# A change to a kernel

A Trainium2 kernel in Tile. Each change is traced through the code before it is run; then its result is given, and at the end why.

## The inputs

From the reference program:

~~~python
D_MODEL = 1024
BATCH = 1
SEQ = 2048
DEPTH = 2
HEAD_DIM = 64
GRID_W = 64
NQ_A = 4
NKV_A = 2
NQ_B = 4
NKV_B = 2
NH_C = 4
NQ_D = 4
NKV_D = 2
DIFF_DIM = HEAD_DIM // 2
BRANCH_W = 4 * HEAD_DIM
D_MIX = 4 * BRANCH_W
D_IN = (2 * NQ_A + 2 * NKV_A) * HEAD_DIM + (2 * NQ_B + 2 * NKV_B) * HEAD_DIM + 4 * NH_C * HEAD_DIM + (2 * NQ_D + 2 * NKV_D) * 2 * DIFF_DIM
Q_BLOCK = 128
WINDOW = 128
NA_KH = 8
NA_KW = 16
ROPE_THETA = 10000.0
EPS = 1e-6
NEG_INF = -1e30
kernel_name = "hybrid_parallel_heads_encoder"
_drawn_inputs = setup_inputs
def setup_inputs(seed: int = 0) -> dict:
    key = jax.random.key(seed)
    ks = jax.random.split(key, 14)
    f32 = jnp.float32
    nrm = lambda k, shp: jax.random.normal(k, shp, dtype=f32)
    return {
        "x": nrm(ks[0], (BATCH, SEQ, D_MODEL)),
        "norm_g": 1.0 + 0.02 * nrm(ks[1], (DEPTH, D_MODEL)),
        "w_in": nrm(ks[2], (DEPTH, D_MODEL, D_IN)) * D_MODEL ** -0.5,
        "w_out": nrm(ks[3], (DEPTH, D_MIX, D_MODEL)) * D_MIX ** -0.5,
        "qn_a": 1.0 + 0.02 * nrm(ks[4], (DEPTH, HEAD_DIM)),
        "kn_a": 1.0 + 0.02 * nrm(ks[5], (DEPTH, HEAD_DIM)),
        "sink_b": 0.5 * nrm(ks[6], (DEPTH, NQ_B)),
        "rpb_c": 0.1 * nrm(ks[7], (DEPTH, NH_C, 2 * NA_KH - 1, 2 * NA_KW - 1)),
        "lam_q1": 0.1 * nrm(ks[8], (DEPTH, DIFF_DIM)),
        "lam_k1": 0.1 * nrm(ks[9], (DEPTH, DIFF_DIM)),
        "lam_q2": 0.1 * nrm(ks[10], (DEPTH, DIFF_DIM)),
        "lam_k2": 0.1 * nrm(ks[11], (DEPTH, DIFF_DIM)),
        "subln_d": 1.0 + 0.02 * nrm(ks[12], (DEPTH, 2 * DIFF_DIM)),
        "final_g": 1.0 + 0.02 * nrm(ks[13], (D_MODEL,)),
    }
def setup_inputs(seed=0):
    import zlib
    import numpy as np
    out = dict(_drawn_inputs(seed))
    spreads = {}
    factors = {'norm_g': 4.137,
     'qn_a': 8.0,
     'kn_a': 8.0,
     'sink_b': 8.0,
     'rpb_c': 8.0,
     'lam_k1': 4.473,
     'subln_d': 8.0,
     'final_g': 2.742}
    for name, (base, spread) in spreads.items():
        noise = np.random.default_rng([zlib.crc32(name.encode()), seed]).standard_normal(out[name].shape)
        drawn = base * np.exp(spread * noise) if base else spread * noise
        out[name] = __import__('jax').numpy.asarray(drawn.astype(out[name].dtype))
    for name, factor in factors.items():
        out[name] = (out[name] * factor).astype(out[name].dtype)
    return out
~~~

## The kernel

This version passes the check below. Parts that the changes do not touch are left out, as marked.

~~~python
import math
from itertools import cycle
from contextlib import ExitStack
import numpy as np
import concourse.bass as bass
import concourse.tile as tile
from concourse import mybir
from concourse._compat import with_exitstack
from concourse.masks import make_identity
F32 = mybir.dt.float32
F32R = mybir.dt.float32r
ACTF = mybir.ActivationFunctionType
ALU = mybir.AluOpType
AX = mybir.AxisListType
PSUM = bass.MemoryType.PSUM
DRAM = bass.MemoryType.DRAM
S = 2048
# ... lines 18 to 23 left out
GAP2 = 2
GAP3 = 0
KQ = 5
EVB = 3
EVC = 3
MS0 = 2
WPT = 13
WOU = 360
KA0 = 16
FR2 = 12.2
# ... lines 34 to 45 left out
def rope_table():
# ... lines 47 to 54 left out
    cc, sc = cs(t % 64, 32)
    cb, sb = cs(t, 64)
# ... lines 57 to 63 left out
def trunk_kernel(ctx, tc, x, norm_g, w_in, w_out, qn_a, kn_a, sink_b, rpb_c, lam_q1, lam_k1, lam_q2, lam_k2,
                 subln_d, final_g, rope, bmask, out, depth=DEPTH):
    nc = tc.nc
    V, A, G, PE = nc.vector, nc.scalar, nc.gpsimd, nc.tensor
    const = ctx.enter_context(tc.tile_pool(name="const", bufs=1, reuse_waits="tile"))
    lay = ctx.enter_context(tc.tile_pool(name="lay", bufs=1, reuse_waits="tile"))
    big = ctx.enter_context(tc.tile_pool(name="big", bufs=10, reuse_waits="tile"))
    big2 = ctx.enter_context(tc.tile_pool(name="big2", bufs=2, reuse_waits="tile"))
    dr = ctx.enter_context(tc.tile_pool(name="dr", bufs=1, space=DRAM))
    idr = const.tile([128, 128], F32R, name="idr")
    with tc.tile_pool(name="idp", bufs=1) as idp:
# ... lines 75 to 159 left out
    def out_proj(l, mx_d, mid=None):
        last = l == depth - 1
        with tc.tile_pool(name="ost", bufs=2, reuse_waits="tile") as ost, tc.tile_pool(name="xp", bufs=2, reuse_waits="tile") as xp, \
                tc.tile_pool(name="os", bufs=4, reuse_waits="tile") as osm, tc.tile_pool(name="ms", bufs=2, reuse_waits="tile") as msp, \
                tc.tile_pool(name="yps", bufs=4, space=PSUM, reuse_waits="tile") as yps:
# ... lines 165 to 215 left out
    wo_tiles, ms_first = [], []
# ... lines 217 to 225 left out
    for l in range(depth):
# ... lines 227 to 258 left out
        ks_d = {(g, b): dr.tile([128, 4, 256 if g == "C" else 128], F32, name=f"ks{g}{l}_{b}") for g in "ABC" for b in range(4)}
# ... lines 260 to 265 left out
        def load_w(wp, st, k, c0, w, act=False, s=None, wt=None):
            if s is None:
                s = st.tile([128, w], F32, tag="st", name="wst")
            nc.sync.dma_start(out=s, in_=w_in[l, k * 128:(k + 1) * 128, c0:c0 + w])
            if wt is None:
                wt = wp.tile([128, 2, w], F32R, tag="w", name="wt")
# ... lines 272 to 278 left out
        def in_proj_k(z, h, wk, k):
            kc = slice(k * 128, (k + 1) * 128)
            PE.matmul(z, lhsT=h[:, 0, kc], rhs=wk[:, 0, :], start=(k == 0), stop=False)
            yield
            PE.matmul(z, lhsT=h[:, 0, kc], rhs=wk[:, 1, :], start=False, stop=False)
            yield
            PE.matmul(z, lhsT=h[:, 1, kc], rhs=wk[:, 0, :], start=False, stop=(k == KD - 1))
# ... lines 286 to 307 left out
        dvx = ExitStack()
        dv = dvx.enter_context(tc.tile_pool(name="dv", bufs=2, reuse_waits="tile"))
        with tc.tile_pool(name="wd", bufs=16, reuse_waits="tile") as wp, tc.tile_pool(name="st", bufs=3, reuse_waits="tile") as st:
            ws = []
            def load_wd():
                stage = []
                if l == 0:
                    for _ in range(2):
                        b = big.tile([128, 5, 384], F32, tag="b", name="wst0")
                        stage += [b[:, i, :] for i in range(5)]
                for c in range(2):
                    ws.append([load_w(wp, st, k, OFF_D + 384 * c, 384, l == 0 and k % 2 == 0, stage.pop(0) if stage else None)
# ... lines 320 to 322 left out
            p1 = ExitStack()
            xtp = p1.enter_context(tc.tile_pool(name="xt", bufs=2, reuse_waits="tile"))
            xh = p1.enter_context(tc.tile_pool(name="xh", bufs=2, reuse_waits="tile"))
            zp = p1.enter_context(tc.tile_pool(name="zd", bufs=2, reuse_waits="tile"))
            zps = p1.enter_context(tc.tile_pool(name="zps", bufs=4, space=PSUM, reuse_waits="tile"))
            tps = p1.enter_context(tc.tile_pool(name="tps", bufs=4, space=PSUM, reuse_waits="tile"))
            vd = big.tile([128, NT, 128], F32, tag="b", name="vd")
            for c in range(2):
                kd0.append(big2.tile([128, S], F32R, tag="b", name="kd0"))
            def x_tile(t):
                xt = xtp.tile([128, D], F32R if l else F32, tag="x", name="xt")
                nc.sync.dma_start(out=xt.bitcast(F32) if l else xt, in_=xres[t])
                h = make_ht(l, t, xt, big if t < HALF else xh, tps, zp)
# ... lines 336 to 345 left out
            def d_post(t, z1, z2):
                rs = rstd[l][:, t:t + 1]
                zq = zp.tile([128, 384], F32, tag="zq", name="zq")
                A.activation(zq, z1, ACTF.Copy, scale=rs)
                zg = zp.tile([128, 256], F32, tag="zg", name="zg")
                V.tensor_scalar(vd[:, t, :], z2[:, 0:128], rs, 0.0, op0=ALU.mult, op1=ALU.add)
                A.activation(zg, z2[:, 128:384], ACTF.Copy, scale=rs)
                gs = zp.tile([128, 2, 128], F32, tag="gs", name="gs")
                gate(zp, zg, gs.rearrange("p a b -> p (a b)"))
# ... lines 355 to 357 left out
                cos, sin = load_rope(zp, t, 256, 32)
                r1, r2 = rope_parts(zp, zq.rearrange("p (h w) -> p h w", h=12), 12, 32, 1, cos, sin)
                qk = zp.tile([128, 12, 32], F32, tag="qk", name="qk")
                G.tensor_tensor(qk, r1, r2, op=ALU.add)
                sp = zp.tile([128, 4, 4, 32], F32R, tag="sp", name="sp")
# ... lines 363 to 367 left out
            def d_stack(t, qk, sp):
                ts = slice(t * 128, (t + 1) * 128)
                p = tps.tile([128, 512], F32, tag="t", name="qT")
                for i in range(2):
                    PE.transpose(p[:, i * 128:(i + 1) * 128], qk[:, 4 * i:4 * i + 4, :].rearrange("p a b -> p (a b)"), idn)
                qt = zp.tile([128, 2, 2, 128], F32R, tag="qt", name="qt")
# ... lines 374 to 379 left out
                p = tps.tile([128, 512], F32, tag="t", name="kT")
# ... lines 381 to 384 left out
                k1 = zp.tile([128, 256], F32R, tag="k1", name="k1")
# ... lines 386 to 389 left out
            for t in range(NT):
                h = hs.pop(t)
                if t == WPT:
                    wb = big.tile([128, 4, 2, 256], F32R, tag="b", name="wb")
                    for k in range(4):
                        s = st.tile([128, 384], F32, tag="st", name="wst")
                        wpre.append(load_w(wp, st, k, OFF_A, 256, True, s[:, 0:256], wb[:, k]))
# ... lines 397 to 399 left out
                for c in range(2):
                    z = zps.tile([128, 384], F32, tag="z", name="z")
                    for k in range(KD):
                        for _ in in_proj_k(z, h, ws[c][k], k):
                            pass
                    zs.append(z)
                cur = d_post(t, *zs)
                if prev is not None:
# ... lines 408 to 410 left out
            p1.close()
        with tc.tile_pool(name="sm", bufs=6, reuse_waits="tile") as sm, \
                tc.tile_pool(name="ov", bufs=2, reuse_waits="tile") as ov, tc.tile_pool(name="pp", bufs=2, reuse_waits="tile") as pp, \
                tc.tile_pool(name="sps", bufs=3, space=PSUM, reuse_waits="tile") as sps, tc.tile_pool(name="ops", bufs=1, space=PSUM, reuse_waits="tile") as ops, \
                tc.tile_pool(name="tps2", bufs=2, space=PSUM, reuse_waits="tile") as tps:
            later = []
            ev = [0]
            vt, kt = {}, {}
            tpool = cycle([tps])
            def evac(dst, src, mode):
                ev[0] += 1
                if mode and ev[0] % mode == 0:
# ... lines 423 to 433 left out
            def flush():
                while later:
                    later.pop(0)[1]()
            def dense_scores(q_list, k_ap, scale, nscale, zacc, p):
                mx = sm.tile([128, 4], F32, tag="mx", name="mx")
                for j in range(4):
                    s = sps.tile([128, 512], F32, tag="s", name="S")
                    c = j * 512
                    for i, q in enumerate(q_list):
                        PE.matmul(s, lhsT=q, rhs=k_ap[:, c:c + 512], start=(i == 0), stop=(i == len(q_list) - 1))
                    V.tensor_scalar(p[:, c:c + 512], s, 1.0, None, op0=ALU.mult, op1=ALU.max, accum_out=mx[:, j:j + 1])
                    tick()
                    if j < 3:
                        yield
                nm = sm.tile([128, 1], F32, tag="nm", name="nm")
                jk = sm.tile([128, 4], F32, tag="jk", name="jk")
                V.tensor_scalar(jk, mx, nscale, None, op0=ALU.mult, op1=ALU.min, accum_out=nm)
                A.activation(p, p, ACTF.Exp, bias=nm, scale=scale, accum_out=zacc)
            def dense_front(u, i):
                p, c = u["p"], slice(i * 256, (i + 1) * 256)
                tp = next(tpool).tile([128, 512], F32, tag="t", name="PTp")
                for h in range(2):
                    for a in range(2):
                        j = i * 2 + a
                        PE.transpose(tp[:, (h * 2 + a) * 128:(h * 2 + a + 1) * 128], p[:, h, j * 128:(j + 1) * 128], idn)
                evac(p[:, :, c], tp.rearrange("p (h k) -> p h k", h=2), u["ev"])
            def dense_back(u):
                js = range(NT) if u["fixed"] else range(NT - 1, -1, -1)
                for n, j in enumerate(js):
                    a = j % 2
                    PE.matmul(u["o"][a * 64:(a + 1) * 64, 0:256], lhsT=u["v"](0, j), rhs=u["p"][:, :, j * 128:(j + 1) * 128],
                              start=(n < 2), stop=(n >= NT - 2))
            def small_front(u, i):
# ... lines 467 to 473 stand in the diff
                        PE.transpose(tp[0:kw, (a * 2 + h) * 128:(a * 2 + h + 1) * 128], ws[h][:, j * kw:(j + 1) * kw], idn)
                w = len(js) * 256
                evac(u["pt"][0:kw, i * 512:i * 512 + w], tp[0:kw, 0:w], u["ev"])
            def small_back(u):
                n, kw = u["n"], u.get("kw", 128)
                for j in range(n):
                    for h in range(2):
                        PE.matmul(u["o"][h * 64:(h + 1) * 64, u["oc"]:u["oc"] + 128], lhsT=u["v"](h, j),
                                  rhs=u["pt"][0:kw, (j * 2 + h) * 128:(j * 2 + h + 1) * 128], start=(j == 0), stop=(j == n - 1))
# ... lines 483 to 486 left out
            def finish2(gg, os, t, fb, o, fp=None, cm=None):
                tp = o if fp is None else fp()[:, 0:128]
                PE.transpose(tp, gg.rearrange("p a b -> p (a b)"), idn)
                if cm is None:
                    m = ov.tile([128, 128], F32, tag="m", name="mix")
                    V.tensor_tensor(m, tp, os, op=ALU.mult)
                    nc.sync.dma_start(out=mx_d[t][:, fb, :], in_=m)
                else:
                    rg, ch = divmod(t, 2)
                    if ch == 0:
                        cm[fb] = cm["pool"].tile([128, 4, 2, 32], F32, tag=f"mc{fb}", name="mixc")
                    m = cm[fb]
                    V.tensor_tensor(m[:, :, ch, :], tp.rearrange("p (r c) -> p r c", r=4), os.rearrange("p (r c) -> p r c", r=4), op=ALU.mult)
                    if ch == 1:
                        for k in range(2):
                            nc.sync.dma_start(out=mx_d[2 * rg + k][:, fb, :], in_=m[:, 2 * k:2 * k + 2, :, :].rearrange("p r x c -> p (r x c)"))
            def take_o(u):
                os = ov.tile([128, 128], F32, tag="os", name="os", bufs=4)
                o = u["o"]
                if u["par"]:
# ... lines 507 to 510 left out
                else:
                    A.copy(os, o[:, u["oc"]:u["oc"] + 128])
                return os
            def fin_plain(u):
                os = take_o(u)
                gg = finish(u["g"], u["rz"])
                for _ in range(u["fd"]):
                    yield
                finish2(gg, os, u["t"], u["fb"], u["o"][:, 256 + u["oc"]:384 + u["oc"]], None, u.get("cm"))
            def fin_d(u):
# ... lines 521 to 528 stand in the diff
                s2 = sm.tile([128, 2], F32, tag="s2", name="s2")
                V.tensor_tensor(s2, tp[:, 0:2], rz2, op=ALU.mult)
                V.tensor_tensor(s2, s2, rz2, op=ALU.mult)
# ... lines 532 to 540 stand in the diff
                V.reciprocal(rz, zt)
                V.tensor_scalar(rz, rz, 0.5, 0.0, op0=ALU.mult, op1=ALU.add)
                return rz
            def load_gate(g, t, i):
                gt = ov.tile([128, 128], F32, tag="gt", name="gt", bufs=7)
                if g == "C":
                    rg, ch = divmod(t, 2)
                    src = bass.AP(tensor=gc_d.tensor, offset=gc_d.offset + (256 * rg + 32 * ch) * 256 + i * 128,
                                  ap=[[16384, 4], [256, 32], [1, 128]])
                    nc.sync.dma_start(out=gt, in_=src)
                else:
                    nc.sync.dma_start(out=gt, in_=(gd_d[t] if g == "D" else gs_d[g, t])[:, i, :])
                return gt
# ... lines 554 to 561 stand in the diff
                for g in groups:
                    ends.append((ends[-1] if ends else 0) + sum(u["ns"] for u in g))
                def s_all():
                    for g in groups:
                        for u in g:
                            for _ in u["s"](u):
                                cnt[0] += 1
                                yield
                sg = s_all()
                fa = 0.0
                def fillers(n):
                    nonlocal fa
# ... lines 574 to 576 left out
                    adv(fill, k)
# ... lines 578 to 581 left out
                def slot(target):
                    fin_all()
                    n = max(0, math.ceil(target - 1e-6) - cnt[0])
                    for _ in range(n):
                        next(sg, None)
                        fillers(f_rate / n)
                    if n == 0:
                        fillers(f_rate)
                while cnt[0] < ends[0]:
                    next(sg)
# ... lines 592 to 597 stand in the diff
                    while cnt[0] < ends[k]:
                        next(sg)
                    flush()
# ... lines 601 to 609 stand in the diff
                    flush()
                    for u in g:
                        u["get_o"](u)
                    for u in g:
                        u["back"](u)
                    for u in g:
                        fins.append(u["fin"](u))
                while fins:
                    fin_all()
                    fillers(f_rate)
            def own_o(u):
                u["o"] = ops.tile([128, 512], F32, tag="o", name="O")
            def d_scores(u):
                kv, t = u["kv"], u["t"]
                q = u["qp"].tile([128, 4, 128], F32R, tag="qd", name="qd")
                for c in range(2):
                    nc.sync.dma_start(out=q[c * 64:(c + 1) * 64, :, :].bitcast(F32).rearrange("p m q -> p (m q)"),
                                      in_=qd_d[t][kv].rearrange("a d m q -> (a d) (m q)"))
                u["g"] = load_gate("D", t, kv)
                u["p"] = pp.tile([128, 2, S], F32, tag="p", name="P")
                u["rz"] = sm.tile([128, 2], F32, tag="rz2", name="rz2")
                for g in range(2):
                    zt = sm.tile([128, 2], F32, tag="zt", name="zt")
                    p1 = u["p1"].tile([128, S], F32, tag="p1", name="P1")
                    for c in range(2):
                        yield from dense_scores([q[:, g * 2 + c, :]], u["k"](c), SC32, -SC32, zt[:, c:c + 1], p1 if c else u["p"][:, g, :])
                        if c == 0:
                            yield
                    def comb(p0=u["p"][:, g, :], p1=p1, zt=zt, g=g):
                        rz = sm.tile([128, 2], F32, tag="rz", name="rz")
                        V.reciprocal(rz, zt)
                        V.tensor_copy(u["rz"][:, g:g + 1], rz[:, 0:1])
                        cf = sm.tile([128, 1], F32, tag="cf", name="cf")
                        V.scalar_tensor_tensor(cf, zt[:, 0:1], nlam, rz[:, 1:2], op0=ALU.mult, op1=ALU.mult)
# ... lines 644 to 651 stand in the diff
                    ss = sm.tile([128, H], F32, tag="ss6", name="ss6")
                    V.tensor_reduce(ss, sq, axis=AX.X, op=ALU.add)
                    return rsqrt(sm, ss, H, 1.0 / 64, "a")
                def rope_ab(grp, t, z3):
                    if grp == "A":
                        cos, sin = load_rope(zp, t, 0, 64)
                        return rope_parts(zp, z3, z3.shape[1], 64, 2, cos, sin)
                    cos, sin = load_rope(zp, t, 128, 64)
                    return rope_parts(zp, z3, z3.shape[1], 64, 1, cos, sin)
                def q_chunk(grp, t, z):
                    rs = rstd[l][:, t:t + 1]
                    zq = zp.tile([128, 256], F32, tag="zq", name="zq")
# ... lines 664 to 670 left out
                    qs = zp.tile([128, 4, 64], F32, tag="qs", name="qs", bufs=3)
# ... lines 672 to 674 left out
                def q_store(grp, t, qs):
                    p = zps.tile([128, 256], F32, tag="z", name="qT")
                    for i in range(2):
                        PE.transpose(p[:, i * 128:(i + 1) * 128], qs[:, i * 128:(i + 1) * 128], idn)
                    qt = zp.tile([128, 2, 2, 128], F32R, tag="qt", name="qt")
# ... lines 680 to 685 left out
                def kv_chunk(grp, t, z):
                    rs = rstd[l][:, t:t + 1]
                    zq = zp.tile([128, 256], F32, tag="zq", name="zkv")
                    A.activation(zq, z, ACTF.Copy, scale=rs)
                    nc.sync.dma_start(out=vs_d[grp][:, t, :], in_=zq[:, 128:256])
                    ks = zp.tile([128, 2, 64], F32, tag="ks", name="ks")
# ... lines 692 to 699 left out
                def g_chunk(grp, t, z):
                    rs = rstd[l][:, t:t + 1]
                    zg = zp.tile([128, 256], F32, tag="zq", name="zg")
                    A.activation(zg, z, ACTF.Copy, scale=rs)
                    gs = zp.tile([128, 2, 128], F32, tag="gs", name="gs")
                    gate(zp, zg, gs.rearrange("p a b -> p (a b)"))
                    nc.sync.dma_start(out=gc_d[t * 128:(t + 1) * 128, :].rearrange("p (a b) -> p a b", a=2) if grp == "C" else gs_d[grp, t],
                                      in_=gs)
                def cq_chunk(grp, t, z):
                    rs = rstd[l][:, t:t + 1]
                    qs = zp.tile([128, 4, 64], F32, tag="qs", name="qs", bufs=3)
# ... lines 711 to 713 left out
                def qc_store(t, qs):
                    p = zps.tile([128, 256], F32, tag="z", name="qT")
                    for i in range(2):
                        PE.transpose(p[:, i * 128:(i + 1) * 128], qs[:, i * 128:(i + 1) * 128], idn)
                    if t % 2 == 0:
                        qcp[0] = zp.tile([128, 2, 2, 2, 4, 32], F32R, tag="qc", name="qc", bufs=1)
                    r0 = (t % 2) * 2
                    qt = qcp[0]
                    for x in range(2):
                        px = p.rearrange("p (k r x c) -> p x k r c", k=2, r=2, x=2)[:, x]
                        hi, lo = qt[:, x, :, 0, r0:r0 + 2, :], qt[:, x, :, 1, r0:r0 + 2, :]
                        A.copy(hi, px)
                        V.tensor_tensor(lo, px, hi.bitcast(F32), op=ALU.subtract)
# ... lines 727 to 730 left out
                def ck_chunk(grp, t, z):
                    zv = zp.tile([128, 256], F32, tag="zq", name="zv")
                    A.activation(zv, z, ACTF.Copy, scale=rstd[l][:, t:t + 1])
                    nc.sync.dma_start(out=ks_d["C", t // 4][:, t % 4, :], in_=zv)
                def cv_chunk(grp, t, z):
                    zv = zp.tile([128, 256], F32, tag="zq", name="zv")
# ... lines 737 to 741 left out
                for g, off in (("A", OFF_A), ("B", OFF_B)):
                    ab += [(g, off, q_chunk), (g, off + 256, kv_chunk), (g, off + 512, g_chunk)]
                cc = [("C", OFF_C, cq_chunk), ("C", OFF_C + 256, ck_chunk), ("C", OFF_C + 512, cv_chunk), ("C", OFF_C + 768, g_chunk)]
                order = [ab[0], cc[1], ab[1], cc[2], ab[3], cc[0], ab[4], ab[2], ab[5], cc[3]]
                plan = [(c, range(h * HALF, h * HALF + HALF)) for h in range(2) for c in order]
                pend_all = []
                def build_ka0():
                    k0 = big.tile([128, S], F32R, tag="b", name="kA0")
                    kt["A"] = [k0]
                    for b in range(8):
                        kl = zp.tile([128, 2, 64], F32R, tag="kl", name="kl0")
                        nc.sync.dma_start(out=kl.bitcast(F32), in_=ks_d["A", b // 2][:, (b % 2) * 2:(b % 2) * 2 + 2, 0:64])
                        yield
                        p = zps.tile([128, 256], F32, tag="z", name="kT0")
# ... lines 756 to 760 left out
                        yield
                side = build_ka0()
                def filler():
# ... lines 764 to 768 left out
                    pend = pend_all
# ... lines 770 to 772 left out
                    wcur = wpre + [load_w(wp, st, k, plan[0][0][1], 256) for k in range(len(wpre), KD)]
                    for i, ((grp, c0, post), tiles) in enumerate(plan):
                        nxt = plan[i + 1] if i + 1 < len(plan) else None
                        wnext = []
                        if i == 6:
                            build_rep(l, bbp)
                        for n, t in enumerate(tiles):
                            lastt = n == len(tiles) - 1
                            if t not in resident:
                                h = big.tile([128, 2, D], F32R, tag="b", name="ht2")
# ... lines 783 to 785 left out
                            z = zps.tile([128, 256], F32, tag="z", name="z")
                            for k in range(KD):
                                for _ in in_proj_k(z, h, wcur[k], k):
                                    yield
                                if k == KQ and len(pend) > 1:
                                    pend.pop(0)()
                                if k == 2 and i >= KA0:
                                    next(side, None)
                                if lastt and nxt and len(wnext) < KD:
                                    wnext.append(load_w(wp, st, len(wnext), nxt[0][1], 256))
                                yield
                            pend.append(post(grp, t, z) or (lambda: None))
                            if nxt and t not in nxt[1]:
                                resident.pop(t)
                                m = nxt[1][n] if len(nxt[1]) == len(tiles) else None
                                if m is not None and m not in resident:
                                    h = big.tile([128, 2, D], F32R, tag="b", name="ht2")
                                    nc.sync.dma_start(out=h.bitcast(F32), in_=ht_d[l, m])
                                    resident[m] = h
                            progress[0] += 1
# ... lines 806 to 812 stand in the diff
                            if (kv, c) not in kds:
                                k_ = big2.tile([128, S], F32R, tag="b", name="kdt")
                                nc.sync.dma_start(out=k_.bitcast(F32), in_=kd_d[0][:, c, :])
                                kds[kv, c] = k_
# ... lines 817 to 835 stand in the diff
                vt[g] = v
            def load_vc(rg):
                w0, nr = c_window(rg)
                v = big.tile([128, 2, 4, 256], F32, tag="b", name="vc")
                for ch in range(2):
                    nc.sync.dma_start(out=v[0:120, ch, 0:nr // 3, :], in_=vc_d[ch, w0:w0 + nr].rearrange("(j r) c e -> (r c) j e", r=3))
                return v
            def k_load(ql, g, b):
                kls = []
                for pr in range(2 if g == "C" else 1):
                    kl = ql.tile([128, 4, 128], F32R, tag="kl", name="kl")
                    nc.sync.dma_start(out=kl.bitcast(F32), in_=ks_d[g, b][:, :, pr * 128:(pr + 1) * 128])
                    kls.append((pr, kl))
                return kls
            def k_build(g, b, kls):
                c = slice(b * 512, (b + 1) * 512)
                for pr, kl in kls:
                    p = tps.tile([128, 512], F32, tag="t", name="kT")
                    for i in range(4):
                        transpose_raw(p[:, i * 128:(i + 1) * 128], kl[:, i, :])
                    if g != "A":
                        k0 = kt[g][2 * pr]
                        A.copy(k0[0:64, c], p[0:64, :])
                        V.tensor_tensor(k0[64:128, c], p[0:64, :], k0[0:64, c].bitcast(F32), op=ALU.subtract)
                    k1 = kt[g][2 * pr + 1]
                    A.copy(k1[64:128, c], p[64:128, :])
                    V.tensor_tensor(k1[0:64, c], p[64:128, :], k1[64:128, c].bitcast(F32), op=ALU.subtract)
            def q_batch(qst, g, t, h0, n):
                x = "A" if g == "A" else "X"
                q = qst.tile([128, n * 256], F32R, tag="q" + x, name="q", bufs=3 if g == "A" else 2)
                for hh in range(2):
                    nc.sync.dma_start(out=q[hh * 64:(hh + 1) * 64, :].bitcast(F32),
                                      in_=qc_d[t // 2][:, t % 2].rearrange("d h k a q -> d (h k a q)") if g == "C" else
                                      qs_d[g, t][:, h0:h0 + n].rearrange("d m a q -> d (m a q)"))
                if g == "C":
                    qv = q.rearrange("p (h k a q) -> p h k a q", h=2, k=2, a=2)
                    return [[qv[:, m % 2, m // 2, a, :] for m in range(4)] for a in range(2)]
                qv = q.rearrange("p (m a q) -> p m a q", a=2, q=128)
                return [[qv[:, m, a, :] for m in range(n)] for a in range(2)]
            def a_scores(u):
                kv, t = u["kv"], u["t"]
                u["pre"]()
                qh, qlo = u["q"]()
                u["g"] = load_gate("A", t, kv)
                zt = sm.tile([128, 2], F32, tag="zt", name="zt")
                u["p"] = pp.tile([128, 2, S], F32, tag="p", name="P")
                for g in range(2):
                    yield from dense_scores([qh[g], qlo[g]], kt["A"][kv], rr_a[:, t, kv * 2 + g:kv * 2 + g + 1],
                                            nrr_a[:, t, kv * 2 + g:kv * 2 + g + 1], zt[:, g:g + 1], u["p"][:, g, :])
                    if g == 0:
                        yield
                u["rz"] = half_recip(zt)
                yield
            def b_scores(u):
                kv, t = u["kv"], u["t"]
                qh, qlo = u["q"]()
                u["g"] = load_gate("B", t, kv)
                j0, j1 = max(t - 1, 0), min(t + 2, NT)
# ... lines 894 to 900 stand in the diff
                    PE.matmul(s[:, 0:n], lhsT=qh[h], rhs=kt["B"][kv][:, j0 * 128:j1 * 128], start=True, stop=False)
                    PE.matmul(s[:, 0:n], lhsT=qlo[h], rhs=kt["B"][kv][:, j0 * 128:j1 * 128], start=False, stop=True)
                    V.tensor_tensor_reduce(out=p[:, g, 0:n], in0=s[:, 0:n], in1=bm[:, mo:mo + n], scale=1.0, scalar=-3e38,
                                           op0=ALU.add, op1=ALU.max, accum_out=mx[:, g:g + 1])
                    if g == 0:
                        yield
                nm = sm.tile([128, 2], F32, tag="nm2", name="nm2")
                V.scalar_tensor_tensor(nm, mx, -SC64, nsnk[:, kv * 2:kv * 2 + 2], op0=ALU.mult, op1=ALU.min)
                es = sm.tile([128, 2], F32, tag="es", name="es")
                V.tensor_tensor(es, snk[:, kv * 2:kv * 2 + 2], nm, op=ALU.add)
                A.activation(es, es, ACTF.Exp)
                zt = sm.tile([128, 2], F32, tag="ztb", name="ztb")
                for g in range(2):
                    A.activation(p[:, g, 0:n], p[:, g, 0:n], ACTF.Exp, bias=nm[:, g:g + 1], scale=SC64, accum_out=zt[:, g:g + 1])
# ... lines 915 to 918 left out
                u["v"] = lambda h, j: vt["B"][:, j0 + j, kv * 64:(kv + 1) * 64]
                yield
            def c_scores(u):
                pr, t = u["kv"], u["t"]
                rg, ch = divmod(t, 2)
                u["pre"]()
                qh, qlo = u["q"]()
                u["g"] = load_gate("C", t, pr)
                w0, nr = c_window(rg)
# ... lines 928 to 934 stand in the diff
                    s = sps.tile([128, 512], F32, tag="s", name="Sc")
                    for i, qq in enumerate((qh, qlo)):
                        PE.matmul(s[:, 0:n].rearrange("p (r c) -> p r c", c=40), lhsT=qq[h], rhs=kc, start=(i == 0), stop=(i == 1))
                    V.tensor_tensor_reduce(out=p[:, g, 0:n], in0=s[:, 0:n], in1=bias[:, h, :], scale=1.0, scalar=-3e38,
                                           op0=ALU.add, op1=ALU.max, accum_out=mx[:, g:g + 1])
                    if g == 0:
                        yield
                nm = sm.tile([128, 2], F32, tag="nm2", name="nm2")
                V.tensor_scalar(nm, mx, -SC64, 0.0, op0=ALU.mult, op1=ALU.add)
                zt = sm.tile([128, 2], F32, tag="ztb", name="ztb")
                for g in range(2):
                    A.activation(p[:, g, 0:n], p[:, g, 0:n], ACTF.Exp, bias=nm[:, g:g + 1], scale=SC64, accum_out=zt[:, g:g + 1])
# ... lines 947 to 949 left out
                u["v"] = lambda h, j: vc[0:120, ch, j, (pr * 2 + h) * 64:(pr * 2 + h + 1) * 64]
                yield
            def a_unit(kv, t, q, pre):
                return dict(kv=kv, t=t, s=a_scores, par=True, ev=EVA1 if kv else EV3, ns=8, nv=8, fin=fin_plain, fb=kv, q=q, pre=pre,
                            front=dense_front, back=dense_back, get_o=own_o, oc=0, fixed=True, fd=4,
# ... lines 955 to 981 stand in the diff
                        builds.extend((g, b, [e]) for e in kls)
                    if t < NT:
                        g = "BC"[ps]
                        nk = None
                        if ps == 0 and t % 4 == 2 and t < 14:
                            nk = "B", t // 4 + 1
# ... lines 988 to 1003 stand in the diff
                            load_bias(l, edge[3], 7, 1)
                        if ps == 1 and t == 2:
                            bint[0] = big2.tile([128, 4, 512], F32, tag="b", name="bint0")[:, :, 0:480]
                            load_bias(l, bint[0], 3, 0)
                        if ps == 0 and t == 8:
                            edge[1] = bint[1][:, :, 0:360]
# ... lines 1010 to 1018 stand in the diff
                    rg, ch = divmod(t, 2)
                    if ch == 0 and pr == 0:
                        cc_["v"] = load_vc(rg)
# ... lines 1022 to 1050 stand in the diff
_INS = ['x', 'norm_g', 'w_in', 'w_out', 'qn_a', 'kn_a', 'sink_b', 'rpb_c', 'lam_q1', 'lam_k1', 'lam_q2', 'lam_k2',
        'subln_d', 'final_g', 'rope', 'bmask']
_OUTS = [((1, 2048, 1024), 'float32')]
def constants():
    return {"rope": rope_table(), "bmask": b_mask()}
def kernel(**inputs):
# ... lines 1057 to 1059 left out
    from concourse import mybir as _mybir
    from concourse.bass_utils import run_bass_kernel_spmd as _run
    inputs = dict(inputs, **constants())
    nc = _bacc.Bacc("TRN2", target_bir_lowering=False, num_devices=1)
    arrays, args = {}, []
    for name in _INS:
        a = _np.ascontiguousarray(inputs[name])
        arrays[f"in_{name}_dram"] = a
        args.append(nc.dram_tensor(f"in_{name}_dram", a.shape, _mybir.dt.from_np(a.dtype), kind="ExternalInput").ap())
    for i, (shape, dtype) in enumerate(_OUTS):
        dt = _mybir.dt.from_np(_np.dtype(dtype))
        args.append(nc.dram_tensor(f"out_{i}_dram", shape, dt, kind="ExternalOutput").ap())
# ... lines 1072 to 1076 left out
~~~

## The check

Each version is built for the chip and then run in the instruction-level simulator with its race detector on. The run must end, and the outputs must be finite and agree with the reference within bounds. A version can fail by a data race, a semaphore race, a deadlock, NaN or inf, wrong values, a read of memory that it has not written, or a refusal by the build. The simulator fills memory that was never written with NaN and refuses most reads of bytes that still belong to an earlier tile. Tile gives a tile its slot at its first write; tiles of one tag take their slots in the order in which the code first writes them, while other ready work may be reordered; a deadlock over slots is found when the kernel is built.

## Change 1, to the kernel above

~~~diff
--- before.py
+++ after.py
@@ -467,7 +467,7 @@
                 ws, n, kw = u["ws"], u["n"], u.get("kw", 128)
                 js = [j for j in (2 * i, 2 * i + 1) if j < n]
                 if i == 0:
-                    u["pt"] = u["ptp"].tile([128, 1024], F32, tag="pt", name="PT")
+                    u["pt"] = X["pt"].tile([128, 1024], F32, tag="pt", name="PT")
                 tp = next(tpool).tile([128, 512], F32, tag="t", name="PTp")
                 for a, j in enumerate(js):
                     for h in range(2):
@@ -521,8 +521,8 @@
                 os = take_o(u)
                 sq = ov.tile([128, 128], F32, tag="sq", name="sq")
                 A.activation(sq, os, ACTF.Square)
-                yield
-                yield
+                for _ in range(u.get("f1", 2)):
+                    yield
                 tp = u["fp"]()
                 PE.matmul(tp[:, 0:2], lhsT=sq, rhs=bones, start=True, stop=True)
                 rz2 = u["rz"]
@@ -532,9 +532,8 @@
                 rr = rsqrt(sm, s2, 2, 1.0 / 64, "d")
                 V.tensor_tensor(rr, rr, rz2, op=ALU.mult)
                 gg = finish(u["g"], rr)
-                yield
-                yield
-                yield
+                for _ in range(u.get("f2", 3)):
+                    yield
                 finish2(gg, os, u["t"], u["fb"], u["o"], u["fp"])
             def half_recip(zt):
                 rz = sm.tile([128, 2], F32, tag="rzh", name="rzh")
@@ -554,8 +553,9 @@
             def adv(g, n):
                 for _ in range(n):
                     next(g, None)
-            def drive(groups, gap, fill, f_rate, extra=None):
+            def drive(groups, fill, f_rate, extra):
                 fins = []
+                k3 = len(units_d)
                 cnt = [0]
                 step = [0]
                 ends = []
@@ -592,6 +592,7 @@
                     fillers(f_rate / 2)
                 for k, g in enumerate(groups):
                     nf = sum(u["nv"] for u in g)
+                    gap = g[0].get("gap", 0)
                     more = ends[k + 1] - ends[k] if k + 1 < len(groups) else 0
                     for i in range(gap):
                         slot(ends[k] + more * (i + 1) / (nf + gap))
@@ -601,9 +602,10 @@
                     i = 0
                     for u in g:
                         for f in range(u["nv"]):
-                            if extra:
+                            if k >= k3 - 1:
                                 extra(step[0])
-                            step[0] += 1
+                            if k >= k3:
+                                step[0] += 1
                             u["front"](u, f)
                             i += 1
                             slot(ends[k] + more * (gap + i) / (nf + gap))
@@ -644,8 +646,12 @@
                         V.scalar_tensor_tensor(p0, p1, cf, p0, op0=ALU.mult, op1=ALU.add)
                     later.append([2, comb])
                     yield
-            with tc.tile_pool(name="st2", bufs=5, reuse_waits="tile") as st, tc.tile_pool(name="w2", bufs=10, reuse_waits="tile") as wp, \
-                    tc.tile_pool(name="z2", bufs=2, reuse_waits="tile") as zp, tc.tile_pool(name="zps2", bufs=2, space=PSUM, reuse_waits="tile") as zps:
+            if True:
+                ph2 = ExitStack()
+                st = ph2.enter_context(tc.tile_pool(name="st2", bufs=5, reuse_waits="tile"))
+                wp = ph2.enter_context(tc.tile_pool(name="w2", bufs=10, reuse_waits="tile"))
+                zp = ph2.enter_context(tc.tile_pool(name="z2", bufs=2, reuse_waits="tile"))
+                zps = ph2.enter_context(tc.tile_pool(name="zps2", bufs=2, space=PSUM, reuse_waits="tile"))
                 def sumsq_heads(z, rs, H):
                     sq = zp.tile([128, H, 64], F32, tag="sq4", name="sq4", bufs=1)
                     A.activation(sq.rearrange("p h w -> p (h w)"), z, ACTF.Square, scale=rs)
@@ -806,7 +812,9 @@
                         wcur = wnext
                 progress = [0]
                 fill = filler()
-                with tc.tile_pool(name="bb", bufs=1, reuse_waits="tile") as bbp, tc.tile_pool(name="p1", bufs=1, reuse_waits="tile") as p1p:
+                bbp = ph2.enter_context(tc.tile_pool(name="bb", bufs=1, reuse_waits="tile"))
+                p1p = ph2.enter_context(tc.tile_pool(name="p1", bufs=1, reuse_waits="tile"))
+                if True:
                     kds = {(0, 0): kd0[0], (0, 1): kd0[1]}
                     def get_kd(kv):
                         def f(c):
@@ -817,19 +825,13 @@
                             return kds[kv, c]
                         return f
                     units = [dict(kv=kv, t=t, k=get_kd(kv), qp=dv, s=d_scores, par=True, ns=16, nv=8, ev=0, fin=fin_d, fb=6 + kv,
-                                  p1=p1p, fixed=False, front=dense_front, back=dense_back, get_o=own_o,
+                                  p1=p1p, fixed=False, gap=GAP2, front=dense_front, back=dense_back, get_o=own_o,
                                   v=lambda h, j, kv=kv: vd[:, j, kv * 64:(kv + 1) * 64]) for kv in range(2) for t in range(NT)]
                     for u in units:
                         u["fp"] = lambda: tps.tile([128, 512], F32, tag="t", name="fin")
                     for u in units[-2:]:
-                        u["fp"] = lambda: zps.tile([128, 256], F32, tag="z", name="fin")
-                    drive([[u] for u in units], GAP2, fill, FR2)
-                for _ in fill:
-                    pass
-                for f in pend_all:
-                    f()
-                for _ in side:
-                    pass
+                        u["f1"], u["f2"] = 3, 5
+                    units_d = [[u] for u in units]
             def load_v(g):
                 v = big2.tile([128, NT, 128], F32, tag="b", name=f"v{g}")
                 nc.sync.dma_start(out=v, in_=vs_d[g])
@@ -894,7 +896,7 @@
                 n = (j1 - j0) * 128
                 mo = 0 if t > 0 else 128
                 mx = sm.tile([128, 2], F32, tag="mxb", name="mxb")
-                p = u["pp"].tile([128, 2, 384], F32, tag="p", name="Pb")
+                p = X["px"].tile([128, 2, 384], F32, tag="p", name="Pb")
                 for g in range(2):
                     h = kv * 2 + g
                     s = sps.tile([128, 512], F32, tag="s", name="Sb")
@@ -928,7 +930,7 @@
                 n = nr * 40
                 bias, vc = u["bias"]()
                 mx = sm.tile([128, 2], F32, tag="mxb", name="mxb")
-                p = u["pp"].tile([128, 2, 480], F32, tag="p", name="Pc")
+                p = X["px"].tile([128, 2, 480], F32, tag="p", name="Pc")
                 for g in range(2):
                     h = pr * 2 + g
                     kc = kt["C"][h].rearrange("p (r c) -> p r c", c=64)[:, w0:w0 + nr, 24 * ch:24 * ch + 40]
@@ -955,27 +957,41 @@
                             v=lambda h, j: vt["A"][:, j, kv * 64:(kv + 1) * 64])
             def pair_o(u):
                 if u["kv"] == 0:
-                    o_bc.append(ops2.tile([128, 512], F32, tag="o", name="Obc"))
+                    o_bc.append(X["ops2"].tile([128, 512], F32, tag="o", name="Obc"))
                 u["o"] = o_bc[-1]
             o_bc = []
-            def small_unit(sc, i, t, q, px, fb, ns, nv, bias=None, pre=lambda: None):
-                return dict(kv=i, t=t, s=sc, par=False, ev=EVC if sc is c_scores else EVB, ns=ns, nv=nv, fin=fin_plain, fb=fb, q=q, pp=px, bias=bias, pre=pre,
-                            front=small_front, back=small_back, get_o=pair_o, oc=128 * i, ptp=ptp, fd=5 + 2 * i)
-            with tc.tile_pool(name="qst", bufs=2, reuse_waits="tile") as qst, tc.tile_pool(name="ql", bufs=2, reuse_waits="tile") as ql, \
-                    tc.tile_pool(name="cb", bufs=1, reuse_waits="tile") as cb, tc.tile_pool(name="px", bufs=4, reuse_waits="tile") as px, \
-                    tc.tile_pool(name="pt", bufs=2, reuse_waits="tile") as ptp, \
-                    tc.tile_pool(name="ops2", bufs=1, space=PSUM, reuse_waits="tile") as ops2, \
-                    tc.tile_pool(name="tps3", bufs=1, space=PSUM, reuse_waits="tile") as tps3:
-                tpool = cycle([tps, tps, tps3])
+            def small_unit(sc, i, t, q, fb, ns, nv, bias=None, pre=lambda: None):
+                return dict(kv=i, t=t, s=sc, par=False, ev=EVC if sc is c_scores else EVB, ns=ns, nv=nv, fin=fin_plain, fb=fb, q=q, bias=bias, pre=pre,
+                            front=small_front, back=small_back, get_o=pair_o, oc=128 * i, fd=5 + 2 * i)
+            X, ph3 = {}, ExitStack()
+            loaded, builds = [], []
+            bint = [None, None]
+            cc_, edge = {}, {}
+            cm, qq = {}, {}
+            def switch():
+                nonlocal tpool
+                for _ in fill:
+                    pass
+                for f in pend_all:
+                    f()
+                for _ in side:
+                    pass
+                flush()
+                ph2.close()
+                for nm, bufs in (("qst", 2), ("ql", 2), ("cb", 1), ("px", 4), ("pt", 2)):
+                    X[nm] = ph3.enter_context(tc.tile_pool(name=nm, bufs=bufs, reuse_waits="tile"))
+                for nm in ("ops2", "tps3"):
+                    X[nm] = ph3.enter_context(tc.tile_pool(name=nm, bufs=1, space=PSUM, reuse_waits="tile"))
+                ph3.enter_context(tc.manual_schedule(engines={mybir.EngineType.PE}))
+                tpool = cycle([tps, tps, X["tps3"]])
+                bint[1] = X["cb"].tile([128, 4, 480], F32, name="bint1")
+                cm["pool"] = X["cb"]
+                prep(0, 0)
+                kt["B"] = [big.tile([128, S], F32R, tag="b", name=f"kB{i}") for i in range(2)]
+                builds.extend(("B", 0, [e]) for e in k_load(X["ql"], "B", 0))
                 load_v("A")
-                kt["B"] = [big.tile([128, S], F32R, tag="b", name=f"kB{i}") for i in range(2)]
-                k_build("B", 0, k_load(ql, "B", 0))
                 load_v("B")
-                loaded, builds = [], []
-                bint = [None, cb.tile([128, 4, 480], F32, name="bint1")]
-                cc_, edge = {}, {}
-                cm = {"pool": cb}
-                qq = {}
+            if True:
                 def prep(ps, t):
                     while loaded:
                         g, b, kls = loaded.pop(0)
@@ -988,16 +1004,16 @@
                         if ps == 0 and t == 4:
                             kt["A"].append(big.tile([128, S], F32R, tag="b", name="kA1"))
                         if ps == 0 and 4 <= t < 8:
-                            loaded.append(("A", t - 4, k_load(ql, "A", t - 4)))
+                            loaded.append(("A", t - 4, k_load(X["ql"], "A", t - 4)))
                         if nk:
-                            loaded.append((*nk, k_load(ql, *nk)))
+                            loaded.append((*nk, k_load(X["ql"], *nk)))
                         if ps == 0 and t == 14:
-                            edge[0] = cb.tile([128, 4, 360], F32, tag="bedge", name="bedge")
+                            edge[0] = X["cb"].tile([128, 4, 360], F32, tag="bedge", name="bedge")
                             load_bias(l, edge[0], 0, 0)
                         if ps == 1 and t == 3:
                             load_bias(l, bint[1], 3, 1)
                         if ps == 1 and t == 8:
-                            edge[2] = cb.tile([128, 4, 360], F32, tag="bedge", name="bedge")
+                            edge[2] = X["cb"].tile([128, 4, 360], F32, tag="bedge", name="bedge")
                             load_bias(l, edge[2], 7, 0)
                         if ps == 1 and t == 14:
                             edge[3] = bint[0][:, :, 0:360]
@@ -1010,9 +1026,9 @@
                             load_bias(l, edge[1], 0, 1)
                             kt["C"] = [big.tile([128, S], F32R, tag="b", name=f"kC{i}") for i in range(4)]
                         if ps == 0 and t >= 12:
-                            loaded.append(("C", t - 12, k_load(ql, "C", t - 12)))
-                        qq["A", ps, t] = q_batch(qst, "A", t, 2 * ps, 2)
-                        qq[g, ps, t] = q_batch(qst, g, t, 0, 4)
+                            loaded.append(("C", t - 12, k_load(X["ql"], "C", t - 12)))
+                        qq["A", ps, t] = q_batch(X["qst"], "A", t, 2 * ps, 2)
+                        qq[g, ps, t] = q_batch(X["qst"], g, t, 0, 4)
                     elif ps == 0:
                         prep(1, 0)
                 def get_bias(t, pr):
@@ -1022,29 +1038,36 @@
                     if rg not in (0, 7):
                         return bint[ch], cc_["v"]
                     return edge[ch + (2 if rg else 0)], cc_["v"]
-                prep(0, 0)
                 units = []
                 for ps in range(2):
                     for t in range(NT):
                         units.append(a_unit(ps, t, lambda t=t, ps=ps: qq["A", ps, t], lambda t=t, ps=ps: prep(ps, t + 1)))
                         for i in range(2):
                             if ps == 0:
-                                units.append(small_unit(b_scores, i, t, lambda t=t: qq["B", 0, t], px, 2 + i, 2,
+                                units.append(small_unit(b_scores, i, t, lambda t=t: qq["B", 0, t], 2 + i, 2,
                                                         (min(t + 2, NT) - max(t - 1, 0) + 1) // 2))
                             else:
-                                units.append(small_unit(c_scores, i, t, lambda t=t: qq["C", 1, t], px, 4 + i, 2, 2,
+                                units.append(small_unit(c_scores, i, t, lambda t=t: qq["C", 1, t], 4 + i, 2, 2,
                                                         lambda t=t, i=i: get_bias(t, i)))
                                 units[-1]["cm"] = cm
+                def a_first(u):
+                    switch()
+                    for _ in range(3):
+                        yield
+                    yield from a_scores(u)
                 def ex3(step):
                     if builds and step % 3 == 1:
                         k_build(*builds.pop(0))
-                    if step == WOU:
+                    if step == WOU and not wo_tiles:
                         for k in range(KD):
                             if k == MS0:
                                 ms_first.append(load_split(mx_d[0].rearrange("p a b -> p (a b)"), dv, "qd"))
                             wo_tiles.append(load_split(w_out[l, k * 128:(k + 1) * 128, :], dv, "qd"))
-                with tc.manual_schedule(engines={mybir.EngineType.PE}):
-                    drive([units[i:i + 3] for i in range(0, len(units), 3)], GAP3, iter(()), 0, ex3)
+                first = units[0]
+                first["ns"] += 3
+                first["s"] = a_first
+                drive(units_d + [units[i:i + 3] for i in range(0, len(units), 3)], fill, FR2, ex3)
+                ph3.close()
         dvx.close()
         prev_mx = mx_d
     out_proj(depth - 1, prev_mx)
~~~

### Trace

1. Hunks in order.
 - `small_front`: the PT tile comes from `X["pt"]`.
 - `fin_d`: its yields are counted by `f1` and `f2`, with defaults 2 and 3.
 - `drive`: `gap` is per group, `k3 = len(units_d)`, `extra` runs for `k >= k3 - 1`, and `step[0]` rises only for `k >= k3`.
 - Pools st2, w2, z2, zps2, bb and p1 go into ExitStack `ph2`.
 - D units get `gap=GAP2`. The last two use a tps tile for `fp`, with yields 3 and 5. The separate D drive and the draining of `fill`, `pend_all` and `side` are removed from that place.
 - `b_scores` and `c_scores`: P tiles come from `X["px"]`.
 - `pair_o`: the tile comes from `X["ops2"]`.
 - `switch()`: drains, closes `ph2`, opens qst, ql, cb, px, pt, ops2, tps3 and the manual PE schedule, then runs `prep(0, 0)`, allocates `kt["B"]`, queues block 0 of B in `builds`, and loads vA and vB. The direct call `k_build("B", 0, ...)` is gone.
 - `prep` uses `X[...]`. `a_first` wraps the first A unit with 3 more yields, and `ex3` guards with `not wo_tiles`. One `drive` runs all the groups with `FR2`.

2. When does `switch()` run? There are 2 x 16 = 32 D groups, indices 0 to 31, so `k3` = 32. Each has `ns` = 16. In `d_scores`, each g gives 3 + 1 + 3 + 1 = 8 yields, which makes 16 for two g, matching `ns`. Thus `ends[31]` = 512. At k=30 the last slot aims at exactly 512, and `s_all` stops suspended at the final D yield. At k=31, group 32 holds A0, B0 and B0': (8+3) + 2 + 2 = 15, so `ends[32]` = 527. The first gap slot aims at 512 + 15/10 = 513.5, so n = 2, and the first `next(sg)` enters `a_first` and `switch()`.

3. Does closing `ph2` cut off live tiles? The last `comb` reads a p1-pool tile. It was appended to `later` before the last D yield, and `switch` calls `flush()` before `ph2.close()`. The z2 users are the pending posts, `fill` and `side`, all drained in the lines above. `fin_d` afterwards uses sm, ov and tps. Those lines close it.

4. PSUM banks: sps 3 + ops 1 + tps 2 = 6. With zps2's 2 that is 8, and after the close ops2 1 + tps3 1 again give 8. At 2 KiB a bank this fits. Pool nesting is also last-in first-out: `ph2` opened after the outer pools, closes whole, and only then does `ph3` open.

5. Is `pp` enough for the overlap? D31 holds one P of 2 bufs. A0 takes the other, which D30 held and has finished with in its back matmuls before k=31. Fine. `tpool` is rebound through `nonlocal`, and both `dense_front` and `small_front` call `next(tpool)` afresh.

6. New names: `X["px"]`, `X["qst"]` and `X["ql"]` are set in `switch` before any A, B or C score. `prep(0, 0)` fills `qq["A",0,0]` and `qq["B",0,0]` before `a_scores` asks for them. `bint[1]` and `cm["pool"]` are also assigned first. `vt["B"]` comes from `load_v("B")`. What remains is the content of `kt["B"]`.

7. Who writes `kt["B"]` columns 0 to 511? Formerly the direct call `k_build("B", 0, k_load(ql, "B", 0))` did, ahead of the drive. Now there is only `builds.extend(("B", 0, [e]) for e in k_load(X["ql"], "B", 0))`, one entry since B has a single `pr`. The tiles from `big.tile(...)` are not written by that line. The sole consumer of `builds` is `ex3`: `if builds and step % 3 == 1: k_build(*builds.pop(0))`.

8. What does `ex3` see in k=31? `step = [0]` at the start, and `if k >= k3: step[0] += 1` has never held for k at most 31. So `if k >= k3 - 1: extra(step[0])` at k=31 passes 0 on each of its 8 fronts. 0 % 3 is 0, not 1, so none of the 8 calls builds anything.

9. When does the first B score read? Slots at k=31 aim at 512 + 15·m/10 for m = 1 to 10, and the final one (after front 8) at 527. A0 fills cnt 513 to 523. The 524th step enters `b_scores` for t=0, kv=0. There j0 = 0 and j1 = 2, and the printed line is `PE.matmul(s[:, 0:n], lhsT=qh[h], rhs=kt["B"][kv][:, j0 * 128:j1 * 128], ...)`, reading columns 0 to 255. The kv=1 unit reads the other tile in steps 526 and 527. All four pairs of matmuls are therefore traced within k=31.

10. Could some other line build it first? `a_scores` runs `u["pre"]()`, that is `prep(0, 1)`. Its loop only moves `loaded` entries into `builds`, and `loaded` is empty then. `t % 4 == 2` is false for t=1. At k=32 `flush()` runs only `comb` closures. The earliest build is front 2 of group 32, where step is 1, after all those reads. The left-out lines in `fillers` and `fin_all` sit beside `adv(fill, k)` and the `fins` list, and nothing printed points from them to `builds`.

11. Could scheduling repair this? Dependencies follow trace order, so the later `A.copy(k0[0:64, c], ...)` becomes a write after the read, not its producer. PE is moreover under `manual_schedule`, so the transposes of `k_build` stay behind the B score matmuls. The matmul reads a tile with no writer before it. The bytes are either unassigned to it or still an earlier `big` tile's.

12. Rest, briefly. Later B blocks: block 1 is loaded by `prep(0, 2)`, queued by `prep(0, 3)` and needed from t=3. It is built at some step ≡ 1 mod 3, as before. `wo_tiles` at step 360: `step` starts from 0 at the first A group exactly as in the old second drive, so the trigger stays there. The longer yields `f1`, `f2` of the last D units are drained by later slots through `fin_all`.

13. Weighing: pool closing, banks and names hold. The B keys for block 0 are certain, on every schedule, to be read by the scores of t=0 before `k_build` writes them. That should show as a refused read of unwritten or foreign bytes. A builder that objects to a read without a writer, or a slot wait that never ends, is the less likely form.

Verdict before the run: it reads memory that it has not written, or goes out of bounds (chance of passing: 4 in 100).

### Result

The version read memory that it had not written, or went out of bounds.

~~~text
RuntimeError: Attempt to read data for sbuf tensor kB0_14897 (id: 2313) accessed memory that's potentially conflicting with
  - ht2_8015 (line 808, id: 1234)
~~~

## Trying a fix

Step 8 found it: `ex3` receives 0 on all eight fronts of k=31, so block 0 stays queued. `kB0_14897` (id 2313) is therefore read by the B scores while its bytes still carry `ht2_8015` (line 808, id 1234). The repair must release that queued build before step 524.

~~~diff
--- before.py
+++ after.py
@@ -1057,5 +1057,5 @@
                     yield from a_scores(u)
                 def ex3(step):
-                    if builds and step % 3 == 1:
+                    if builds and (step == 0 or step % 3 == 1):
                         k_build(*builds.pop(0))
                     if step == WOU and not wo_tiles:
~~~

Both gap slots end at count 515, after `switch()`; front 0 then builds block 0 into both B tiles, before scores 524 to 527. Only this entry is queued at step 0, so later builds and `WOU` keep their places. The two `tps` tiles are evacuated at once and add no bank. A fault hidden until now, in slot waits under the manual PE order or in the merged drive, is the main risk. Chance of passing: 80 in 100.

The patched version passed the check.

The run confirms that serving the queue at step 0 cures the fault: block 0 is built just before front 0 of k=31, from the entry that `switch()` queued after issuing its load. One statement of the forecast is false. "The two `tps` tiles": for B, `range(2 if g == "C" else 1)` gives one entry, so `k_build` takes one tile and writes both B tiles from it. Counted one by one, the first gap slot ends at count 514 and the second at 515, which leaves the argument as it was. Nothing of the change is given up. The patched version was not run on a chip.

## Why change 1 failed

The deciding rule comes from the way Tile tracks dependencies, in the order of the trace: a read traced before its writer has no producer, and a later build can only be ordered behind it. Before the change, the direct call `k_build("B", 0, k_load(ql, "B", 0))` stood ahead of the second `drive` and protected the score lines. A chip would be harmed too, since the t=0 scores would use bytes that are not the B keys (not run).

The trace in hindsight. The forecast was right. Steps 7 to 9 decided it, and they hold: the sole consumer of `builds`, the eight calls with 0, and the B read at count 524. Step 10 passed over left-out lines in `fillers` and `fin_all`, and the result agrees that they build nothing in time. Step 11 left open whether the bytes were unassigned or an earlier `big` tile's; the message settles it as the latter. The closures in steps 3, 4, 5, 6 and 12 are supported by the pass of the patched version in the simulator only.

To carry over. When a direct build call before a software-pipelined drive is turned into a queued entry, work out the counter values at which the queue is served and compare the first such point with the first lookahead read of the tile, especially where two drives are merged and the counter stands still.
